# A change to a kernel

A Trainium2 kernel in raw Bass. Each change is traced through the code before it is run; then its result is given, and at the end why.

## The inputs

From the reference program:

~~~python
D_MODEL = 1024
BATCH = 1
SEQ = 512
DEPTH = 2
DEC_BATCH = 1
DEC_SEQ = 64
PAST_LEN = 256
CHUNK = 64
HEAD_DIM = 64
H_A = 4
KV_A = 2
G_A = H_A // KV_A
WINDOW_A = 128
PREV_A = WINDOW_A // CHUNK
H_B = 4
D_B = HEAD_DIM
H_C = 4
PREV_C = 8
WINDOW_C = PREV_C * CHUNK
C_REL_CLIP = 128
T5_BUCKETS = 32
T5_MAX_DIST = 128
T5_HEADS = H_A + H_B
Q_A = H_A * HEAD_DIM
KVW_A = KV_A * HEAD_DIM
W_B = H_B * 2 * D_B
W_C = H_C * HEAD_DIM
IN_COLS = Q_A + 2 * KVW_A + 3 * W_B + 3 * W_C
MIX_WIDTH = H_A * HEAD_DIM + W_B + W_C
D_FF = -(-8 * D_MODEL // (3 * 256)) * 256
QBLOCK = 128
NEG_INF = -1e30
kernel_name = "hybrid_chunk_streaming_encoder_step"
_drawn_inputs = setup_inputs
def setup_inputs(seed: int = 0) -> dict:
    key = jax.random.key(seed)
    ks = jax.random.split(key, 32)
    def nrm(k, shape, s):
        return jax.random.normal(k, shape, jnp.float32) * s
    ra = min(WINDOW_A, PAST_LEN)
    rc = min(WINDOW_C, PAST_LEN)
    return {
        "x_prompt": nrm(ks[0], (BATCH, SEQ, D_MODEL), 1.0),
        "x_sample": nrm(ks[1], (DEC_BATCH, DEC_SEQ, D_MODEL), 1.0),
        "cache_a_k": nrm(ks[2], (DEPTH, DEC_BATCH, ra, KV_A, HEAD_DIM), 1.0),
        "cache_a_v": nrm(ks[3], (DEPTH, DEC_BATCH, ra, KV_A, HEAD_DIM), 1.0),
        "cache_b_k": nrm(ks[4], (DEPTH, DEC_BATCH, PAST_LEN, H_B, 2 * D_B), 1.0),
        "cache_b_v": nrm(ks[5], (DEPTH, DEC_BATCH, PAST_LEN, H_B, 2 * D_B), 1.0),
        "cache_c_k": nrm(ks[6], (DEPTH, DEC_BATCH, rc, H_C, HEAD_DIM), 1.0),
        "cache_c_v": nrm(ks[7], (DEPTH, DEC_BATCH, rc, H_C, HEAD_DIM), 1.0),
        "norm_attn": 1.0 + nrm(ks[8], (DEPTH, D_MODEL), 0.01),
        "w_in": nrm(ks[9], (DEPTH, D_MODEL, IN_COLS), D_MODEL ** -0.5),
        "sinks_a": nrm(ks[10], (DEPTH, H_A), 0.5),
        "lam_q1": nrm(ks[11], (DEPTH, D_B), 0.1),
        "lam_k1": nrm(ks[12], (DEPTH, D_B), 0.1),
        "lam_q2": nrm(ks[13], (DEPTH, D_B), 0.1),
        "lam_k2": nrm(ks[14], (DEPTH, D_B), 0.1),
        "subln_b": 1.0 + nrm(ks[15], (DEPTH, 2 * D_B), 0.01),
        "rel_bias_c": nrm(ks[16], (DEPTH, 2 * C_REL_CLIP + 1, H_C), 0.1),
        "t5_table": nrm(ks[17], (T5_BUCKETS, T5_HEADS), 0.1),
        "w_out": nrm(ks[18], (DEPTH, MIX_WIDTH, D_MODEL), MIX_WIDTH ** -0.5),
        "norm_ffn": 1.0 + nrm(ks[19], (DEPTH, D_MODEL), 0.01),
        "w_gate": nrm(ks[20], (DEPTH, D_MODEL, D_FF), D_MODEL ** -0.5),
        "w_up": nrm(ks[21], (DEPTH, D_MODEL, D_FF), D_MODEL ** -0.5),
        "w_down": nrm(ks[22], (DEPTH, D_FF, D_MODEL), D_FF ** -0.5),
        "norm_final": 1.0 + nrm(ks[23], (D_MODEL,), 0.01),
    }
def setup_inputs(seed=0):
    import zlib
    import numpy as np
    out = dict(_drawn_inputs(seed))
    spreads = {}
    factors = {'norm_attn': 4.429,
     'sinks_a': 64.0,
     'subln_b': 21.597,
     'rel_bias_c': 8.0,
     'norm_ffn': 6.106,
     'norm_final': 195.898,
     'cache_b_k': 8.0,
     'cache_b_v': 8.0}
    for name, (base, spread) in spreads.items():
        noise = np.random.default_rng([zlib.crc32(name.encode()), seed]).standard_normal(out[name].shape)
        drawn = base * np.exp(spread * noise) if base else spread * noise
        out[name] = __import__('jax').numpy.asarray(drawn.astype(out[name].dtype))
    for name, factor in factors.items():
        out[name] = (out[name] * factor).astype(out[name].dtype)
    return out
~~~

## The kernel

This version passes the check below. Parts that the changes do not touch are left out, as marked.

~~~python
from contextlib import ExitStack
import concourse.bass as bass
from concourse import mybir
F32 = mybir.dt.float32
F32R = mybir.dt.float32r
ALU = mybir.AluOpType
ACT = mybir.ActivationFunctionType
AX_X = mybir.AxisListType.X
P = 128
CHUNK = 64
HD = 64
NEG_INF = -1e30
LAM_INIT = [0.2, 0.8 - 0.6 * 2.718281828459045 ** -0.3]
BACK = 384
WIDE = BACK + P
ROW = WIDE + P
UNIT = 8
class Job:
    def __init__(self, kind, head, block):
        self.kind, self.head, self.block = kind, head, block
        self.sample = block == 4
        self.rows = 64 if self.sample else P
# ... lines 23 to 35 left out
def encoder(nc, ins, outs, bias_rows_dram):
    DEPTH, D, _ = ins["w_in"].shape
    S = ins["x_prompt"].shape[1]
    TS = ins["x_sample"].shape[1]
    T = S + TS
    KD = D // P
    FF = ins["w_gate"].shape[2] // P
    NIN = ins["w_in"].shape[2] // P
    H2 = T // 2
    ST = S // P
    assert (S, TS, KD, NIN, FF) == (512, 64, 8, 22, 22)
    DOWN_SIZES = [8, 8, 6]
    IN0, OUT0 = 0, NIN
# ... lines 49 to 51 left out
    SLOTS = 2
    BLOCKS = (3, 2, 4, 1, 0)
    groups = [(i, [Job("A", 2 * i + e, b) for b in BLOCKS for e in range(2)]) for i in range(2)]
    groups += [(6 + i, [Job("C", 2 * i + e, b) for b in BLOCKS for e in range(2)]) for i in range(2)]
    groups += [(2 + h, [Job("B", h, b) for b in BLOCKS]) for h in range(4)]
    jobs = [j for _, js in groups for j in js]
    NJ = len(jobs)
# ... lines 59 to 61 left out
    HEADS = [("A", h) for h in range(4)] + [("C", h) for h in range(4)] + [("B", h) for h in range(4)]
# ... lines 63 to 67 left out
        j.bias = HEADS.index((j.kind, j.head))
# ... lines 69 to 72 left out
    for what in (True, False):
# ... lines 74 to 86 left out
    IN_TILES = [("k", 2, 2), ("qa", 0, 0), ("qa", 1, 1), ("v", 3, None)]
# ... lines 88 to 93 left out
    row_tiles = [p for p, (what, _, _) in enumerate(IN_TILES) if what in "kv"]
    v_tiles = [p for p in row_tiles if IN_TILES[p][0] == "v"]
    k_tiles = [p for p in row_tiles if IN_TILES[p][0] == "k"]
    slots = [[] for _ in range(4 * NIN + 14)]
    slots[0].append(("first",))
# ... lines 99 to 121 stand in the diff
        at = max(at, 4 * v_tile + 6)
        later(at, 7, ("scores", j.n))
        later(at + 1, -1, ("weigh", j.n))
# ... lines 125 to 135 stand in the diff
        slots[s] = [step for _, step in sorted(late[s] + [(0, step) for step in slots[s]], key=lambda x: x[0])]
    plan = [step for slot in slots for step in slot]
# ... lines 138 to 143 stand in the diff
    with ctx:
        used = []
# ... lines 146 to 159 left out
        AC0 = RS0 + TB
        OR0 = AC0 + 2 * TB
# ... lines 162 to 167 stand in the diff
        NPLACE = 11
        MX0 = ACT0 + NPLACE * TB
# ... lines 170 to 188 left out
        sel_t5 = sb_at("sel_t5", [32, ROW], TAB0)
        sel_c = sb_at("sel_c", [P, 2, ROW], TAB0 + ROW * 4)
        rows_t5 = sb_at("rows_t5", [8, ROW], TAB0 + 3 * ROW * 4)
        rows_c = sb_at("rows_c", [4 * DEPTH, ROW], TAB0 + 4 * ROW * 4)
        t5 = sb_at("t5", [32, 8], TAB0 + 5 * ROW * 4)
        rel = sb_at("rel", [P, 2, DEPTH, 4], TAB0 + 5 * ROW * 4 + 64)
        lam_in = sb_at("lam_in", [P, 4, DEPTH, HD], TAB0 + 5 * ROW * 4 + 256)
        lam_pr = sb_at("lam_pr", [P, DEPTH, 2, HD], TAB0 + 5 * ROW * 4 + 256 + 4 * DEPTH * HD * 4)
        gain_rows = sb_at("gain_rows", [(2 * DEPTH + 1) * KD + DEPTH, P],
                          TAB0 + 5 * ROW * 4 + 256 + 6 * DEPTH * HD * 4)
# ... lines 199 to 207 left out
        bias = [sb_at(f"bias{i}", [P, WIDE], BI0 + i * WIDE * 4) for i in range(4)]
# ... lines 209 to 214 left out
        def small(name, shape):
            t = sb_at(name, shape, place[0])
            place[0] = -(-used[-1] // 32) * 32
            return t
        ident = small("ident", [P, P])
        ones = small("ones", [P, P])
        gains = small("gains", [P, (2 * DEPTH + 1) * KD + DEPTH])
        mix_scale = small("mix_scale", [P, DEPTH, KD])
        neg_lam = small("neg_lam", [P, DEPTH])
        lam_s = small("lam_s", [P, DEPTH, 2])
        lam_e = small("lam_e", [P, DEPTH, 2])
# ... lines 226 to 232 stand in the diff
        sink_e = small("sink_e", [P, 20])
        inv = small("inv", [P, NS])
# ... lines 235 to 241 stand in the diff
        bank = [pair[i // 2][:, i % 2, :] for i in range(8)]
        def halves(t):
            return t.rearrange("p (a b) -> p a b", a=2)
        def sem(name):
            return ctx.enter_context(nc.semaphore(name))
        raw_landed = [sem(f"raw_landed{j}") for j in range(SLOTS)]
# ... lines 248 to 269 left out
        copied_dve = sem("copied_dve")
# ... lines 271 to 277 stand in the diff
        mix_hi_ready = sem("mix_hi_ready")
        mix_lo_ready = sem("mix_lo_ready")
        x_ready = sem("x_ready")
        x_hi_ready = sem("x_hi_ready")
# ... lines 282 to 286 left out
        rms_ready = sem("rms_ready")
# ... lines 288 to 294 left out
        ident_landed = sem("ident_landed")
# ... lines 296 to 301 stand in the diff
        gains_turned = sem("gains_turned")
        gains_ready = sem("gains_ready")
        rows5_done = sem("rows5_done")
        rowsc_done = sem("rowsc_done")
        rows_ready = sem("rows_ready")
        bias_a_stored = sem("bias_a_stored")
        bias_stored = sem("bias_stored")
        lam_step = sem("lam_step")
        lam_exp = sem("lam_exp")
        consts_ready = sem("consts_ready")
        k_stored = sem("k_stored")
        v_stored = sem("v_stored")
        cache_stored = sem("cache_stored")
# ... lines 315 to 321 left out
        NORMS = 2
# ... lines 323 to 335 left out
        def _(sp):
# ... lines 337 to 364 left out
            for t in range(5):
# ... lines 366 to 368 left out
                sp.dma_start(dst, y_rows[t][0:P if t < ST else TS, :]).then_inc(y_stored, 16)
            sp.wait_ge(y_stored, 16 * 5)
        LANDS = UNITS // 2 + 1
        def landed(eng, l, j, pos):
            extra = 1 if type(pos) is not int or pos + j > 0 else 0
            eng.wait_ge(raw_landed[j], 16 * (LANDS * l + pos // 2 + 1 + extra))
        @block.gpsimd
# ... lines 376 to 393 stand in the diff
                pool.memset(sq_sum[:], 0.0).then_inc(sq_zeroed, 1)
                pool.wait_ge(sq_zeroed, norm + 1)
                with pool.Fori(0, KD // 2) as i:
                    for j in range(2):
                        pool.wait_ge(sq_ready, KD * norm + 2 * i + j + 1)
                        pool.wait_ge(sq_added, KD * norm + 2 * i + j + 1)
# ... lines 400 to 415 stand in the diff
                pool.wait_ge(bias_landed, 16 * (len(HEADS) * l + 4))
                for h in range(4):
                    pool.memset(bias[h][0:64, 2 * P - 64:2 * P], 8 * NEG_INF).then_inc(bias_ready, 1)
                    pool.memset(bias[h][64:P, 0:64], 8 * NEG_INF).then_inc(bias_ready, 1)
            def load_bias(l, n):
                kind, h = HEADS[n]
# ... lines 422 to 425 left out
            def store_rows(l, p):
# ... lines 427 to 441 left out
                first = out.shape[0] - TS
                pool.dma_start(out[first:first + TS, h0:h1, :],
                               rows[0:TS, ST, :].rearrange("p (h d) -> p h d", h=h1 - h0)).then_inc(stored, 16)
            def layer(l):
                if l:
                    pool.wait_ge(unit_done, UNITS * l + SLOTS)
# ... lines 448 to 456 stand in the diff
                    if step[0] == "scores":
# ... lines 458 to 480 stand in the diff
            pool.wait_ge(v_stored, 16 * 14 * DEPTH)
# ... lines 482 to 498 left out
        def _(act):
            def load_caches(l):
                for rows, name, landed_sem in ((kc_rows, "k", kc_landed), (vc, "v", vc_landed)):
                    act.dma_start(rows[:, 0:P], ins[f"cache_a_{name}"][l, 0].rearrange("p h d -> p (h d)"))\
                        .then_inc(landed_sem, 16)
                    act.dma_start(rows[:, P:9 * P].rearrange("p (r c) -> p r c", r=2),
                                  ins[f"cache_b_{name}"][l, 0].rearrange("(r p) h d -> p r (h d)", p=P))\
                        .then_inc(landed_sem, 16)
# ... lines 507 to 518 stand in the diff
            for n, name in enumerate(("lam_q1", "lam_k1", "lam_q2", "lam_k2")):
# ... lines 520 to 526 stand in the diff
            def split_hi(l, j, pos, n=UNIT):
                landed(act, l, j, pos)
                act.wait_ge(unit_done, UNITS * l + pos + j + 1)
                nc.scalar.activation(w_hi[j][:, 0:n, :], raw[j][:, 0:n, :], ACT.Copy).then_inc(w_hi_ready, 1)
# ... lines 531 to 537 stand in the diff
                    act.wait_ge(sq_added, KD * norm + m)
                nc.scalar.activation(sq[m % 2][:], x[:, m, :], ACT.Square).then_inc(sq_ready, 1)
            def root(norm, src):
                act.wait_ge(sq_total, norm + 1)
                nc.scalar.activation(halves(rstd[:]), src, ACT.Sqrt, bias=eps6[:, 0:1], scale=1.0 / D)\
                    .then_inc(rms_ready, 1)
            act.wait_ge(rows5_done, 2)
            nc.scalar.activation(rows_t5[:, 0:512], bank[4][0:8, :], ACT.Copy, scale=8.0).then_inc(rows_ready, 1)
# ... lines 546 to 563 stand in the diff
                act.wait_ge(shift_ready, NJ * l + j.n + 1)
                for m in range(j.maps):
                    s = j.s0 + m
                    pr = probs[s % NPR]
                    nc.scalar.activation(pr[0:j.rows, 0:j.width], pr[0:j.rows, 0:j.width], ACT.Exp,
                                         bias=shift[0:j.rows, s:s + 1], scale=0.125,
                                         accum_out=total[0:j.rows, s:s + 1]).then_inc(exp_done, 1)
                if j.kind == "A":
                    a = j.n
                    nc.scalar.activation(sink_e[0:j.rows, a:a + 1], sinks8[0:j.rows, l, j.head:j.head + 1], ACT.Exp,
                                         bias=shift[0:j.rows, s:s + 1], scale=0.125).then_inc(sink_done, 1)
# ... lines 575 to 589 left out
            def mix_hi_out(l, g, part):
# ... lines 591 to 593 left out
                nc.scalar.activation(mix_hi[:, m, a:b], bank[7][:, 0:b - a], ACT.Copy,
                                     scale=mix_scale[:, l, m:m + 1]).then_inc(mix_hi_ready, 1)
            def layer(l):
                for step in plan:
                    what, arg = step[0], step[-1] if len(step) == 1 else step[1]
                    if what == "split_hi":
# ... lines 600 to 605 stand in the diff
                        exps(l, jobs[arg])
                    elif what == "turn":
# ... lines 608 to 612 left out
                    elif what == "cache":
                        act.wait_ge(rows_turned, COPIED * l + copied_at[step])
                        k = min(4, 13 - 4 * arg)
                        nc.scalar.copy(kcT[:, 4 * arg:4 * arg + k, :],
                                       bank[7][:, 0:k * P].rearrange("p (t c) -> p t c", c=P)).then_inc(rows_copied, 1)
                    elif what == "rows":
                        act.wait_ge(rows_turned, COPIED * l + copied_at[step])
                        if IN_TILES[arg][0] == "k":
                            n = k_tiles.index(arg)
                            if step[2] == 0 and (l or n):
# ... lines 623 to 645 stand in the diff
                        root(NORMS * l + 1, pair[2][:, :, 0:H2])
                    split_hi(l, 0, GU0 + 2 * f + 2)
# ... lines 648 to 684 left out
            for t in range(5):
                rows = P if t < ST else TS
                act.wait_ge(y_turned, t + 1)
                nc.scalar.activation(y_rows[t][0:rows, 0:D // 2], y_pair(t)[0:rows, 0, :], ACT.Copy,
                                     scale=y_rstd[0:rows, t:t + 1]).then_inc(y_left_ready, 1)
        @block.vector
        def _(dve):
            dve.sem_inc(w_lo_ready, SLOTS)
            dve.wait_ge(x_turned, 1)
            nc.vector.tensor_copy(x[:, :, S:T], bank[0].rearrange("p (k c) -> p k c", c=TS)).then_inc(sample_ready, 1)
            def split_lo(l, j, pos, n=UNIT):
                dve.wait_ge(w_hi_ready, UNITS * l + pos + j + 1)
                nc.vector.tensor_tensor(w_lo[j][:, 0:n, :], raw[j][:, 0:n, :], w_hi[j][:, 0:n, :].bitcast(F32),
                                        ALU.subtract).then_inc(w_lo_ready, 1)
# ... lines 699 to 705 stand in the diff
                dve.wait_ge(rms_ready, norm + 1)
                nc.vector.reciprocal(rstd[:], rstd[:]).then_inc(rstd_ready, 1)
                dve.wait_ge(rstd_ready, norm + 1)
            for m in range(KD):
                dve.wait_ge(x_turned, m + 2)
                nc.vector.tensor_copy(x[:, m, 0:S], bank[m][:]).then_inc(x_ready, 1)
                if m > 0:
                    feed(0, m - 1)
                if m == 1:
                    split_lo(0, 0, IN0)
# ... lines 716 to 722 stand in the diff
                                                   lam_in[:, 2 * n + 1, l, :], 1.0, 0.0, ALU.mult, ALU.add,
# ... lines 724 to 734 stand in the diff
            dve.wait_ge(lam_step, 6 + 4 * DEPTH)
# ... lines 736 to 739 left out
            def proj_out(l, p, h):
                if h == 0:
                    dve.wait_ge(half_done, NIN * l + p + 1)
                else:
                    dve.wait_ge(unit_done, UNITS * l + IN0 + p + SLOTS + 1)
                what, _, where = IN_TILES[p]
                dst = vT[v_tiles.index(p) % 2] if what == "v" else proj[:, where]
                nc.vector.tensor_tensor(dst[:, h * H2:(h + 1) * H2], bank[in_bank(p) + h][:, 0:H2], rstd[:, h * H2:(h + 1) * H2],
                                        ALU.mult).then_inc(proj_ready, 1)
# ... lines 749 to 808 left out
            def mix_lo_out(l, g, part):
# ... lines 810 to 812 left out
                nc.vector.scalar_tensor_tensor(out=mix_lo[:, m, a:b], in0=bank[7][:, 0:b - a],
                                               scalar=mix_scale[:, l, m:m + 1], in1=mix_hi[:, m, a:b].bitcast(F32),
                                               op0=ALU.mult, op1=ALU.subtract).then_inc(mix_lo_ready, 1)
            def x_out(l, norm, m, j, unit, split=True):
                dve.wait_ge(unit_done, UNITS * l + unit + SLOTS + 1)
                nc.vector.tensor_tensor(halves(x[:, m, :]), pair[j][:, :, 0:H2], halves(x[:, m, :]), ALU.add)\
# ... lines 819 to 825 stand in the diff
                    feed(norm, m)
            def layer(l):
                for step in plan:
                    what, arg = step[0], step[-1] if len(step) == 1 else step[1]
                    if what == "split_lo":
# ... lines 831 to 839 stand in the diff
                        if step[2] == 2:
                            proj_out(l, arg, 0)
# ... lines 842 to 854 left out
                    elif what == "norm":
                        o_norm(l, arg)
# ... lines 857 to 867 stand in the diff
                        inverse_root(NORMS * l + 1)
# ... lines 869 to 905 left out
            for t in range(5):
                rows = P if t < ST else TS
                dve.wait_ge(y_turned, t + 1)
                nc.vector.tensor_scalar(y_rows[t][0:rows, D // 2:D], y_pair(t)[0:rows, 1, :], y_rstd[0:rows, t:t + 1],
                                        None, ALU.mult).then_inc(y_right_ready, 1)
        @block.tensor
        def _(pe):
# ... lines 913 to 919 stand in the diff
                nc.tensor.matmul(bank[4 + n][0:8, 0:b - a], t5[:], sel_t5[:, a:b], start=True, stop=True)\
                    .then_inc(rows5_done, 1)
            pe.wait_ge(x_landed[ST], 16)
# ... lines 923 to 927 left out
            pe.wait_ge(rows_ready, 2)
            for t in range(ST):
                pe.wait_ge(x_landed[t], 16)
                for k in range(KD):
                    if t == 0 and k == 0:
                        pe.wait_ge(sample_ready, 1)
                    mm = nc.tensor.transpose(bank[k][:, t * P:(t + 1) * P], x_rows[:, t, k * P:(k + 1) * P], ident[:])
# ... lines 935 to 942 stand in the diff
                                              rel[:, h].rearrange("p l h -> p (l h)"), sel_c[:, h, a:b],
                                              start=h == 0, stop=h == 1)
                    mm.then_inc(rowsc_done, 1)
# ... lines 946 to 956 left out
            def unit_ready(l, pos):
# ... lines 958 to 964 stand in the diff
                mm.then_inc(sq_total, 1)
# ... lines 966 to 973 left out
            def scores(l, j):
# ... lines 975 to 1011 left out
                v_tile = {"A": 0, "B": 3 + j.head, "C": 1 + j.head // 2}[j.kind]
                c_new = {"A": HD * (j.head // 2), "B": 0, "C": HD * (j.head % 2)}[j.kind]
                pe.wait_ge(rows_copied, COPIED * l + copied_at["rows", v_tiles[v_tile], 1])
# ... lines 1015 to 1022 left out
                                          start=n == 0, stop=n == len(j.keys) - 1)
                mm.then_inc(pv_done, 1)
# ... lines 1025 to 1030 stand in the diff
                else:
                    pe.wait_ge(rows_copied, COPIED * l + copied_at[last])
            def mix_turn(l, step):
                _, g, part = step
                if groups[g][1][0].kind == "B":
                    pe.wait_ge(o_normed, 4 * l + groups[g][1][0].head + 1)
# ... lines 1037 to 1059 left out
            KC_ORDER += [P + 4 * P * r + P * h for h in range(4) for r in range(2)]
            def cache_turn(l, step):
# ... lines 1062 to 1069 stand in the diff
            def in_product(p, k, h):
                j = p % 2
# ... lines 1072 to 1077 left out
            def first_tiles(l):
                LAG = 3
                unit_ready(l, IN0)
                for k in range(KD + LAG):
                    if k < KD:
                        pe.wait_ge(x_lo_ready, KD * NORMS * l + k + 1)
                        for h in range(2):
# ... lines 1085 to 1090 stand in the diff
            def quarter(l, p, c):
                h = c // 2
                if c == 0:
                    unit_ready(l, IN0 + p)
                if p > 2 and c % 2 == 0:
                    pe.wait_ge(proj_ready, 2 * NIN * l + (h + 1 if p == 3 else 2 * p - 1 + h))
                for k in range(4 * (c % 2), 4 * (c % 2) + 4):
                    in_product(p, k, h)
            def out_tile(l, m, k, first, last):
                for wt, xt in ((w_hi[m], mix_hi), (w_hi[m], mix_lo), (w_lo[m], mix_hi)):
                    for h in range(2):
                        mm = nc.tensor.matmul(pair[m][:, h, 0:H2], wt[:, k, :], xt[:, k, h * H2:(h + 1) * H2],
                                              start=first and wt is w_hi[m] and xt is mix_hi,
                                              stop=last and wt is w_lo[m])
                if last:
                    mm.then_inc(unit_done, 1)
            def layer(l):
                for step in plan:
# ... lines 1109 to 1122 stand in the diff
                            unit_ready(l, OUT0 + m)
                            if m == 0:
                                pe.wait_ge(proj_ready, 2 * NIN * (l + 1))
# ... lines 1126 to 1140 left out
                    elif what == "rows":
                        rows_turn(l, step)
# ... lines 1143 to 1150 stand in the diff
                        pe.wait_ge(x_ready, KD * (NORMS * l + 1) + m - 3)
                    times(pair[m % 4], m % 2, 0, KD, mix_hi, mix_lo, 0, True, True)
                def gu_step(f, i, first):
                    for j in range(2):
                        unit_ready(l, GU0 + 2 * f + j)
                        if first == 0:
                            pe.wait_ge(x_ready, KD * (NORMS * l + 2) - 2)
# ... lines 1158 to 1227 left out
    rel = np.arange(ROW - 1) - (BACK + P - 1)
# ... lines 1229 to 1231 left out
    sel_t5 = np.zeros((32, ROW), np.float32)
    sel_t5[bucket, np.arange(ROW - 1)] = 1
    entry = np.clip(-rel, -128, 128) + 128 - 1
    sel_c = np.zeros((256, ROW), np.float32)
# ... lines 1236 to 1242 left out
    arrays, ins, outs = {}, {}, {}
# ... lines 1244 to 1246 left out
        ins[name] = nc.dram_tensor(f"in_{name}", a.shape, mybir.dt.from_np(a.dtype), kind="ExternalInput").ap()
    for name, shape in OUTPUTS.items():
        outs[name] = nc.dram_tensor(f"out_{name}", shape, F32, kind="ExternalOutput").ap()
# ... lines 1250 to 1253 left out
~~~

## The check

Each version is built for the chip and then run in the instruction-level simulator with its race detector on. The run must end, and the outputs must be finite and agree with the reference within bounds. A version can fail by a data race, a semaphore race, a deadlock, NaN or inf, wrong values, a read of memory that it has not written, or a refusal by the build. The simulator fills memory that was never written with NaN and refuses most reads of bytes that still belong to an earlier tile.

## Change 1, to the kernel above

~~~diff
--- before.py
+++ after.py
@@ -99,23 +99,30 @@
     for s in range(8, 4 * NIN):
         slots[s].append(("quarter", s // 4, s % 4))
     OUT_ORDER = [m for m, _ in groups[:-1]]
-    early = [(m, n) for m in range(2) for n in range(len(OUT_ORDER))]
-    for i, (m, n) in enumerate(early):
-        slots[4 * NIN + i].append(("out", m, n))
+    SECOND = 4
+    for n in range(len(OUT_ORDER)):
+        slots[4 * NIN + n].append(("out", 0, n))
+    for n in range(SECOND):
+        slots[4 * NIN + len(OUT_ORDER) + 1 + n].append(("out", 1, n))
     late = {}
     def later(s, order, step):
         late.setdefault(s, []).append((order, step))
-    later(0, 8, ("split_hi", 2))
-    later(0, 9, ("split_lo", 2))
-    for p in range(2, NIN):
+    slots[0] += [("split_hi", 2), ("split_lo", 2), ("sums",), ("split_hi", 3), ("split_lo", 3), ("first_out", 1)]
+    for p in range(3, NIN):
         later(4 * p, 8, ("split_hi", p + 1))
         later(4 * p + 1, 9, ("split_lo", p + 1))
-    later(9, 0, ("sums",))
+    taken = set()
+    def shared_later(s, order, step):
+        while s in taken:
+            s += 1
+        taken.add(s)
+        later(s, order, step)
+        return s
+    for p in row_tiles:
+        s = shared_later(max(4 * p + 5, 9), 5, ("rows", p, 0))
+        shared_later(s + 1, 5, ("rows", p, 1))
     for n in range(4):
-        later(11 + n, 6, ("cache", n))
-    for p in row_tiles:
-        later(max(4 * p + 5, 15), 5, ("rows", p, 0))
-        later(max(4 * p + 6, 16), 5, ("rows", p, 1))
+        shared_later(11 + n, 6, ("cache", n))
     at = 0
     for j in jobs:
         v_tile = v_tiles[{"A": 0, "C": 1 + j.head // 2, "B": 3 + j.head}[j.kind]]
@@ -125,11 +132,13 @@
         later(at + 2, 1, ("turn", j.n))
         later(at + 3, 2, ("values", j.n))
         if j is groups[j.group][1][-1]:
-            more = 0 if j.n == NJ - 1 else 1
+            s = at + 4
             if j.kind == "B":
-                later(at + 4 + more, 3, ("norm", j.group))
-            later(at + 6 + more, 4, ("mix", j.group, 0))
-            later(at + 7 + more, 4, ("mix", j.group, 1))
+                later(s, 3, ("norm_root", j.group))
+                s += 1 if j.n == NJ - 1 else 2
+                later(s, 3, ("norm", j.group))
+            s = shared_later(s + 1, 4, ("mix", j.group, 0))
+            shared_later(s + 1, 4, ("mix", j.group, 1))
         at += 1
     slots += [[] for _ in range(max(late) + 1 - len(slots))]
     for s in late:
@@ -138,6 +147,10 @@
     shared = [step for step in plan if step[0] in ("rows", "cache", "mix")]
     before = dict(zip(shared[1:], shared))
     copied_at = {step: n + 1 for n, step in enumerate(x for x in shared if x[0] != "mix")}
+    for j in jobs:
+        v_tile = v_tiles[{"A": 0, "C": 1 + j.head // 2, "B": 3 + j.head}[j.kind]]
+        assert plan.index(("rows", v_tile, 1)) < plan.index(("values", j.n))
+    assert plan.index(("cache", 3)) < plan.index(("scores", 0))
     mixed_at = {step: n + 1 for n, step in enumerate(x for x in shared if x[0] == "mix")}
     COPIED = len(copied_at)
     ctx = ExitStack()
@@ -162,6 +175,8 @@
         PR0 = OR0 + 5 * P * 4
         NPR, NPT = 5, 2
         SM0 = PR0 + NPR * WIDE * 4
+        def gain_column(norm, k):
+            return 2 * DEPTH * KD + k if norm == 2 * DEPTH else (norm % 2 * DEPTH + norm // 2) * KD + k
         x = sb_at("x", [P, KD, T], X0)
         ff_hi = sb_at("ff_hi", [P, FF, T], ACT0, F32R)
         ff_lo = sb_at("ff_lo", [P, FF, T], ACT0 + FF * TB, F32R)
@@ -226,7 +241,6 @@
         sinks = small("sinks", [P, DEPTH, 4])
         sinks8 = small("sinks8", [P, DEPTH, 4])
         eps6 = small("eps6", [P, 1])
-        half = small("half", [P, 5])
         top = small("top", [P, NS])
         shift = small("shift", [P, NS])
         total = small("total", [P, NS])
@@ -235,7 +249,6 @@
         ratio = small("ratio", [P, 20])
         y_rstd = small("y_rstd", [P, 5])
         o_sq = small("o_sq", [P, 20])
-        o_ms = small("o_ms", [P, 20])
         o_rs = small("o_rs", [P, 20])
         assert BASE + max(used) <= nc.sbuf_usable_end, (BASE + max(used), nc.sbuf_usable_end)
         pair = [ctx.enter_context(nc.psum_tensor(f"pair{i}", [P, 2, 512], F32)) for i in range(4)]
@@ -271,7 +284,6 @@
         pv_done = sem("pv_done")
         o_ready = sem("o_ready")
         o_sq_ready = sem("o_sq_ready")
-        o_ms_ready = sem("o_ms_ready")
         o_rs_ready = sem("o_rs_ready")
         o_normed = sem("o_normed")
         mix_turned = sem("mix_turned")
@@ -296,6 +308,7 @@
         x_landed = [sem(f"x_landed{t}") for t in range(5)]
         small_landed = sem("small_landed")
         t5_landed = sem("t5_landed")
+        c_landed = sem("c_landed")
         tables_landed = sem("tables_landed")
         x_turned = sem("x_turned")
         sample_ready = sem("sample_ready")
@@ -376,18 +389,13 @@
         def _(pool):
             pool.memset(ones[:], 1.0).then_inc(consts_ready, 1)
             pool.memset(eps6[:], 1e-6).then_inc(consts_ready, 1)
-            pool.memset(half[:], -0.5).then_inc(consts_ready, 1)
             pool.memset(o_sq[:], 0.0).then_inc(consts_ready, 1)
             pool.memset(mix_scale[:], 1.0).then_inc(consts_ready, 1)
+            pool.dma_start(t5[:], ins["t5_table"]).then_inc(t5_landed, 16)
+            pool.dma_start(sel_t5[:], ins["sel_t5"]).then_inc(t5_landed, 16)
             for l in range(DEPTH):
-                pool.dma_start(gain_rows[2 * l * KD:(2 * l + 1) * KD, :],
-                               ins["norm_attn"][l].rearrange("(k p) -> k p", p=P)).then_inc(small_landed, 16)
-                pool.dma_start(gain_rows[(2 * l + 1) * KD:(2 * l + 2) * KD, :],
-                               ins["norm_ffn"][l].rearrange("(k p) -> k p", p=P)).then_inc(small_landed, 16)
-            pool.dma_start(gain_rows[2 * DEPTH * KD:(2 * DEPTH + 1) * KD, :],
-                           ins["norm_final"].rearrange("(k p) -> k p", p=P)).then_inc(small_landed, 16)
-            pool.dma_start(gain_rows[(2 * DEPTH + 1) * KD:(2 * DEPTH + 1) * KD + DEPTH, :],
-                           ins["subln_b"]).then_inc(small_landed, 16)
+                pool.dma_start(rel[:, :, l, :], ins["rel_bias_c"][l, 1:2 * P + 1].rearrange("(a p) h -> p a h", p=P))\
+                    .then_inc(c_landed, 16)
             def squares(norm, first_wait):
                 if first_wait is not None:
                     pool.wait_ge(sq_total, first_wait)
@@ -400,16 +408,18 @@
                         pool.tensor_tensor(sq_sum[:], sq_sum[:], sq[j][:], ALU.add).then_inc(sq_added, 1)
                 pool.wait_ge(sq_added, KD * (norm + 1) + 1)
             pool.sem_inc(sq_added, 1)
+            def store_bias_rows(first, rows, stored):
+                for i in range(0, 4, 2):
+                    pool.dma_start(bias_rows_dram[first + i:first + i + 2],
+                                   rows[i:i + 2].unsqueeze(1).broadcast_to([2, P, ROW])).then_inc(stored, 16)
             pool.wait_ge(rows_ready, 2)
-            pool.wait_ge(x_landed[ST - 1], 16)
-            pool.dma_start(bias_rows_dram[0:4], rows_t5[0:4].unsqueeze(1).broadcast_to([4, P, ROW]))\
-                .then_inc(bias_a_stored, 16)
+            pool.wait_ge(raw_landed[0], 16)
+            store_bias_rows(0, rows_t5[0:4], bias_a_stored)
+            pool.dma_start(sel_c[:], ins["sel_c"].rearrange("a p r -> p a r")).then_inc(c_landed, 16)
             squares(0, None)
-            pool.dma_start(bias_rows_dram[4:8], rows_t5[4:8].unsqueeze(1).broadcast_to([4, P, ROW]))\
-                .then_inc(bias_stored, 16)
             flat = bias_rows_dram.rearrange("i p r -> i (p r)")
             skewed = flat[:, P - 1:P - 1 + P * (ROW - 1)].rearrange("i (p c) -> i p c", c=ROW - 1)
-            pool.wait_ge(bias_a_stored, 16)
+            pool.wait_ge(bias_a_stored, 32)
             def load_biases_a(l):
                 for h in range(4):
                     pool.dma_start(bias[h][:, 0:2 * P], skewed[h, :, BACK - P:WIDE]).then_inc(bias_landed, 16)
@@ -448,9 +458,9 @@
                 load_biases_a(l)
                 if l == 0:
                     pool.wait_ge(rows_ready, 4)
-                    pool.dma_start(bias_rows_dram[8:8 + 4 * DEPTH],
-                                   rows_c[:].unsqueeze(1).broadcast_to([4 * DEPTH, P, ROW])).then_inc(bias_stored, 16)
-                    pool.wait_ge(bias_stored, 32)
+                    for m in range(DEPTH):
+                        store_bias_rows(8 + 4 * m, rows_c[4 * m:4 * m + 4], bias_stored)
+                    store_bias_rows(4, rows_t5[4:8], bias_stored)
                 for step in plan:
                     if step[0] == "rows" and step[2] == 1:
                         store_rows(l, step[1])
@@ -458,23 +468,24 @@
                         j = jobs[step[1]]
                         if bias_used[j.bias] == j.s0 + j.maps and j.bias + 4 < len(HEADS):
                             pool.wait_ge(biased, NS * l + bias_used[j.bias])
+                            if l == 0 and j.bias == 0:
+                                pool.wait_ge(bias_stored, 32 * (DEPTH + 1))
                             load_bias(l, j.bias + 4)
-                    if step[0] == "norm":
+                    if step[0] == "norm_root":
                         h = groups[step[1]][1][0].head
                         a, b = 5 * h, 5 * h + 5
                         pool.wait_ge(o_sq_ready, NB * l + b)
-                        pool.tensor_scalar(o_ms[:, a:b], o_sq[:, a:b], 1.0 / P, 1e-5, ALU.mult, ALU.add)\
-                            .then_inc(o_ms_ready, 1)
-                        pool.wait_ge(o_ms_ready, 4 * l + h + 1)
-                        pool.tensor_tensor(o_rs[:, a:b], o_ms[:, a:b], half[:], ALU.pow).then_inc(o_rs_ready, 1)
+                        pool.tensor_scalar(o_rs[:, a:b], o_sq[:, a:b], 1e-5 * P, -0.5, ALU.add, ALU.pow)\
+                            .then_inc(o_rs_ready, 1)
+                if l == 0:
+                    for which in ("k", "v"):
+                        pool.dma_start(outs[f"sample_a_{which}"][:, 0, 0:64], ins[f"cache_a_{which}"][:, 0, 64:128])\
+                            .then_inc(cache_stored, 16)
+                        pool.dma_start(outs[f"sample_c_{which}"][:, 0, 0:192], ins[f"cache_c_{which}"][:, 0, 64:256])\
+                            .then_inc(cache_stored, 16)
                 pool.wait_ge(mix_turned, 2 * NG * (l + 1))
                 squares(NORMS * l + 1, NORMS * l + 1)
                 squares(NORMS * l + 2, NORMS * l + 2)
-            for which in ("k", "v"):
-                pool.dma_start(outs[f"sample_a_{which}"][:, 0, 0:64], ins[f"cache_a_{which}"][:, 0, 64:128])\
-                    .then_inc(cache_stored, 16)
-                pool.dma_start(outs[f"sample_c_{which}"][:, 0, 0:192], ins[f"cache_c_{which}"][:, 0, 64:256])\
-                    .then_inc(cache_stored, 16)
             layers(pool, layer)
             pool.wait_ge(cache_stored, 64)
             pool.wait_ge(k_stored, 16 * 14 * DEPTH)
@@ -507,12 +518,14 @@
                     act.dma_start(rows[:, 9 * P:13 * P].rearrange("p (r c) -> p r c", r=2),
                                   ins[f"cache_c_{name}"][l, 0].rearrange("(r p) h d -> p r (h d)", p=P))\
                         .then_inc(landed_sem, 16)
-            act.dma_start(t5[:], ins["t5_table"]).then_inc(t5_landed, 16)
-            act.dma_start(sel_t5[:], ins["sel_t5"]).then_inc(t5_landed, 16)
-            act.dma_start(sel_c[:], ins["sel_c"].rearrange("a p r -> p a r")).then_inc(tables_landed, 16)
-            for l in range(DEPTH):
-                act.dma_start(rel[:, :, l, :], ins["rel_bias_c"][l, 1:2 * P + 1].rearrange("(a p) h -> p a h", p=P))\
-                    .then_inc(tables_landed, 16)
+            act.dma_start(gain_rows[0:DEPTH * KD, :], ins["norm_attn"].rearrange("l (k p) -> (l k) p", p=P))\
+                .then_inc(small_landed, 16)
+            act.dma_start(gain_rows[DEPTH * KD:2 * DEPTH * KD, :], ins["norm_ffn"].rearrange("l (k p) -> (l k) p", p=P))\
+                .then_inc(small_landed, 16)
+            act.dma_start(gain_rows[2 * DEPTH * KD:(2 * DEPTH + 1) * KD, :],
+                          ins["norm_final"].rearrange("(k p) -> k p", p=P)).then_inc(small_landed, 16)
+            act.dma_start(gain_rows[(2 * DEPTH + 1) * KD:(2 * DEPTH + 1) * KD + DEPTH, :],
+                          ins["subln_b"]).then_inc(small_landed, 16)
             act.dma_start(sinks[:].rearrange("p l h -> p (l h)"),
                           ins["sinks_a"].rearrange("l h -> (l h)").unsqueeze(0).broadcast_to([P, 4 * DEPTH]))\
                 .then_inc(tables_landed, 16)
@@ -520,7 +533,6 @@
                 act.dma_start(lam_in[:, n].rearrange("p l d -> p (l d)"),
                               ins[name].rearrange("l d -> (l d)").unsqueeze(0).broadcast_to([P, DEPTH * HD]))\
                     .then_inc(tables_landed, 16)
-            load_caches(0)
             act.wait_ge(gains_turned, 1)
             nc.scalar.activation(gains[:], bank[7][:, 0:(2 * DEPTH + 1) * KD + DEPTH], ACT.Copy)\
                 .then_inc(gains_ready, 1)
@@ -531,7 +543,7 @@
             def feed(norm, m):
                 act.wait_ge(x_ready, KD * norm + m + 1)
                 nc.scalar.activation(xg_hi[:, m, :], x[:, m, :], ACT.Copy,
-                                     scale=gains[:, norm * KD + m:norm * KD + m + 1]).then_inc(x_hi_ready, 1)
+                                     scale=gains[:, gain_column(norm, m):gain_column(norm, m) + 1]).then_inc(x_hi_ready, 1)
                 squares(norm, m)
             def squares(norm, m):
                 if KD * norm + m > 0:
@@ -546,18 +558,14 @@
             nc.scalar.activation(rows_t5[:, 512:ROW], bank[5][0:8, 0:ROW - 512], ACT.Copy, scale=8.0)\
                 .then_inc(rows_ready, 1)
             act.wait_ge(gains_ready, 1)
-            act.wait_ge(consts_ready, 5)
+            act.wait_ge(consts_ready, 4)
             for m in range(KD):
                 feed(0, m)
                 if m == 0:
                     split_hi(0, 0, IN0)
                 if m == 2:
                     split_hi(0, 1, IN0)
-            act.wait_ge(rowsc_done, 2)
-            nc.scalar.activation(rows_c[:, 0:512], bank[6][0:4 * DEPTH, :], ACT.Copy, scale=8.0)\
-                .then_inc(rows_ready, 1)
-            nc.scalar.activation(rows_c[:, 512:ROW], bank[7][0:4 * DEPTH, 0:ROW - 512], ACT.Copy, scale=8.0)\
-                .then_inc(rows_ready, 1)
+            load_caches(0)
             act.wait_ge(lam_step, 4)
             nc.scalar.activation(lam_e[:], lam_s[:], ACT.Exp).then_inc(lam_exp, 1)
             def exps(l, j):
@@ -600,6 +608,12 @@
                         split_hi(l, arg % 2, arg // 2 * 2)
                     elif what == "sums":
                         root(NORMS * l, pair[3][:, :, 0:H2])
+                    elif what == "quarter" and l == 0 and step[1:] == (2, 1):
+                        act.wait_ge(rowsc_done, 2)
+                        nc.scalar.activation(rows_c[:, 0:512], bank[6][0:4 * DEPTH, :], ACT.Copy, scale=8.0)\
+                            .then_inc(rows_ready, 1)
+                        nc.scalar.activation(rows_c[:, 512:ROW], bank[7][0:4 * DEPTH, 0:ROW - 512], ACT.Copy,
+                                             scale=8.0).then_inc(rows_ready, 1)
                     elif what == "out" and step[1:] == (0, 0):
                         split_hi(l, 1, OUT0)
                     elif what == "scores":
@@ -623,23 +637,19 @@
                                 act.wait_ge(k_stored, 16 * (14 * l + 2 * n))
                             dst = k_rows
                         else:
-                            if l == 0 and step[2] == 0 and arg == v_tiles[0]:
-                                act.wait_ge(bias_a_stored, 16)
-                                act.wait_ge(bias_stored, 32)
+                            if l == 0 and step[2] == 0 and arg == v_tiles[1]:
+                                act.wait_ge(bias_a_stored, 32)
+                                act.wait_ge(bias_stored, 32 * (DEPTH + 1))
                             dst = v_rows[:, v_tiles.index(arg)]
                         if step[2] == 0:
                             nc.scalar.copy(dst[:, 0:ST, :], bank[7].rearrange("p (t c) -> p t c", c=P))\
                                 .then_inc(rows_copied, 1)
                         else:
                             nc.scalar.copy(dst[0:TS, ST, :], bank[7][0:TS, 0:P]).then_inc(rows_copied, 1)
-                def out_step(i, j):
-                    if j == 1:
-                        split_hi(l, 0, OUT0 + 2 * i + 2)
-                    elif i > 0:
-                        split_hi(l, 1, OUT0 + 2 * i)
-                    feed(NORMS * l + 1, 2 * i + j)
                 for m in range(KD):
-                    out_step(m // 2, m % 2)
+                    if m < KD - 1:
+                        split_hi(l, m % 2, OUT0 + 2 + m // 2 * 2)
+                    feed(NORMS * l + 1, m)
                 def gu_step(f, i, last=False):
                     split_hi(l, 1, GU0 + 2 * f)
                     if f is first_f:
@@ -699,7 +709,7 @@
             def feed(norm, m):
                 dve.wait_ge(x_hi_ready, KD * norm + m + 1)
                 nc.vector.scalar_tensor_tensor(out=xg_lo[:, m, :], in0=x[:, m, :],
-                                               scalar=gains[:, norm * KD + m:norm * KD + m + 1],
+                                               scalar=gains[:, gain_column(norm, m):gain_column(norm, m) + 1],
                                                in1=xg_hi[:, m, :].bitcast(F32), op0=ALU.mult, op1=ALU.subtract)\
                     .then_inc(x_lo_ready, 1)
             def inverse_root(norm):
@@ -716,7 +726,7 @@
                 if m == 3:
                     split_lo(0, 1, IN0)
             feed(0, KD - 1)
-            dve.wait_ge(tables_landed, 16 * (6 + DEPTH))
+            dve.wait_ge(tables_landed, 16 * 5)
             for l in range(DEPTH):
                 for n in range(2):
                     nc.vector.tensor_tensor_reduce(lam_pr[:, l, n, :], lam_in[:, 2 * n, l, :],
@@ -724,11 +734,12 @@
                                                    lam_s[:, l, n:n + 1]).then_inc(lam_step, 1)
             nc.vector.tensor_scalar(sinks8[:], sinks[:], 8.0, None, ALU.mult).then_inc(lam_step, 1)
             dve.wait_ge(gains_ready, 1)
-            dve.wait_ge(consts_ready, 5)
+            dve.wait_ge(consts_ready, 4)
             for l in range(DEPTH):
                 c = (2 * DEPTH + 1) * KD + l
                 for h in range(4):
-                    nc.vector.tensor_scalar(mix_scale[:, l, 2 + h:3 + h], gains[:, c:c + 1], 1.0 - LAM_INIT[l], None,
+                    nc.vector.tensor_scalar(mix_scale[:, l, 2 + h:3 + h], gains[:, c:c + 1],
+                                            (1.0 - LAM_INIT[l]) * P ** 0.5, None,
                                             ALU.mult).then_inc(lam_step, 1)
             dve.wait_ge(lam_exp, 1)
             nc.vector.tensor_tensor(neg_lam[:], lam_e[:, :, 1], lam_e[:, :, 0], ALU.subtract).then_inc(lam_step, 1)
@@ -819,7 +830,7 @@
                     .then_inc(x_ready, 1)
                 if norm == NORMS * DEPTH:
                     dve.wait_ge(x_ready, KD * norm + m + 1)
-                    c = KD * norm + m
+                    c = gain_column(norm, m)
                     nc.vector.tensor_scalar(yT[:, m, :], x[:, m, :], gains[:, c:c + 1], None, ALU.mult)\
                         .then_inc(y_ready, 1)
                 elif split:
@@ -831,9 +842,11 @@
                         split_lo(l, arg % 2, arg // 2 * 2)
                     elif what == "sums":
                         inverse_root(NORMS * l)
-                        for p in range(2):
-                            for h in range(2):
-                                proj_out(l, p, h)
+                        for h in range(2):
+                            proj_out(l, 0, h)
+                    elif what == "first_out":
+                        for h in range(2):
+                            proj_out(l, arg, h)
                     elif what == "quarter":
                         if step[2] == 0 and arg > 2:
                             proj_out(l, arg - 1, 1)
@@ -857,11 +870,10 @@
                     elif what == "mix":
                         mix_lo_out(l, arg, step[2])
                 for m in range(KD):
-                    if m % 2:
-                        split_lo(l, 0, OUT0 + m + 1)
-                    elif m:
-                        split_lo(l, 1, OUT0 + m)
-                    x_out(l, NORMS * l + 1, m, m % 4, OUT0 + m)
+                    x_out(l, NORMS * l + 1, m, m % 4, OUT0 + m, False)
+                    if m < KD - 1:
+                        split_lo(l, m % 2, OUT0 + 2 + m // 2 * 2)
+                    feed(NORMS * l + 1, m)
                 def gu_step(f, i, first=False):
                     split_lo(l, 1, GU0 + 2 * f)
                     if first:
@@ -913,7 +925,7 @@
             pe.sem_inc(unit_done, SLOTS)
             pe.wait_ge(ident_landed, 16)
             NGR = (2 * DEPTH + 1) * KD + DEPTH
-            pe.wait_ge(small_landed, 16 * (2 * DEPTH + 2))
+            pe.wait_ge(small_landed, 16 * 4)
             nc.tensor.transpose(bank[7][:, 0:NGR], gain_rows[:], ident[0:NGR, 0:NGR]).then_inc(gains_turned, 1)
             pe.wait_ge(t5_landed, 32)
             for n, (a, b) in enumerate(((0, 512), (512, ROW))):
@@ -935,8 +947,8 @@
                     if t == ST - 1:
                         mm.then_inc(x_turned, 1)
             def rows_of_c():
-                pe.wait_ge(tables_landed, 16 * (6 + DEPTH))
-                pe.wait_ge(x_ready, KD)
+                pe.wait_ge(c_landed, 16 * (DEPTH + 1))
+                pe.wait_ge(rms_ready, 1)
                 for n, (a, b) in enumerate(((0, 512), (512, ROW))):
                     for h in range(2):
                         mm = nc.tensor.matmul(bank[6 + n][0:4 * DEPTH, 0:b - a],
@@ -958,7 +970,7 @@
                 pe.wait_ge(w_lo_ready, UNITS * l + pos + SLOTS + 1)
             def norm_sums(norm, acc):
                 pe.wait_ge(sq_added, KD * norm + KD + 1)
-                pe.wait_ge(consts_ready, 5)
+                pe.wait_ge(consts_ready, 4)
                 for h in range(2):
                     mm = nc.tensor.matmul(acc[:, h, 0:H2], ones[:], sq_sum[:, h * H2:(h + 1) * H2],
                                           start=True, stop=True)
@@ -1025,6 +1037,8 @@
             def bank7_free(l, step):
                 last = before.get(step)
                 if last is None:
+                    pe.wait_ge(rms_ready, NORMS * l + 1)
+                    pe.wait_ge(rows_ready, 4)
                     return
                 if last[0] == "mix":
                     pe.wait_ge(mix_lo_ready, 2 * NG * l + mixed_at[last])
@@ -1062,8 +1076,6 @@
                 n = step[1]
                 pe.wait_ge(kc_landed, 48 * (l + 1))
                 bank7_free(l, step)
-                if n == 0:
-                    pe.wait_ge(rms_ready, NORMS * l + 1)
                 for i, c in enumerate(KC_ORDER[4 * n:4 * n + 4]):
                     mm = nc.tensor.transpose(bank[7][:, i * P:(i + 1) * P], kc_rows[:, c:c + P], ident[:])
                 mm.then_inc(rows_turned, 1)
@@ -1085,6 +1097,10 @@
                             in_product(0, k, h)
                     if k == LAG:
                         unit_ready(l, IN0 + 1)
+                    if k == KD + LAG - 1:
+                        if l == 0:
+                            pe.wait_ge(x_ready, KD)
+                        norm_sums(NORMS * l, pair[3])
                     if k >= LAG:
                         for h in range(2):
                             in_product(1, k - LAG, h)
@@ -1109,14 +1125,10 @@
                     what, arg = step[0], step[-1] if len(step) == 1 else step[1]
                     if what == "first":
                         first_tiles(l)
-                        if l == 0:
-                            rows_of_c()
-                    elif what == "sums":
-                        if l == 0:
-                            pe.wait_ge(rows_ready, 4)
-                        norm_sums(NORMS * l, pair[3])
                     elif what == "quarter":
                         quarter(l, arg, step[2])
+                        if l == 0 and step[1:] == (2, 1):
+                            rows_of_c()
                     elif what == "out":
                         m, n = step[1:]
                         if n == 0:
@@ -1143,8 +1155,10 @@
                     elif what == "cache":
                         cache_turn(l, step)
                 pe.wait_ge(mix_lo_ready, 2 * NG * (l + 1))
-                for m in range(2):
-                    out_tile(l, m, groups[-1][0], False, True)
+                out_tile(l, 0, groups[-1][0], False, True)
+                for k in OUT_ORDER[SECOND:]:
+                    out_tile(l, 1, k, False, False)
+                out_tile(l, 1, groups[-1][0], False, True)
                 for m in range(2, KD):
                     unit_ready(l, OUT0 + m)
                     if m >= 4:
~~~

### Trace

1. Hunks in order.
- Plan: `out` steps of tile 1 shrink to four; `sums` and `split_*` 3 move to slot 0, where `split_*` 2 already stood; `shared_later` gives rows, cache and mix steps separate slots; `first_out` and `norm_root` are new; two asserts.
- `gain_column` added; `half`, `o_ms`, `o_ms_ready` removed; `c_landed` added.
- Pool: four const memsets; t5, sel_t5, rel and sel_c loads move to it; bias-row stores are split in pairs; power fused; cache copies move into layer 0.
- Act: gain loads, later `load_caches(0)`, `rows_c` copies at quarter (2,1), table waits moved to `v_tiles[1]`, out loop rewritten.
- DVE: `first_out`, out loop, `tables_landed` 80, `mix_scale` factor.
- PE: `norm_sums` inside `first_tiles`, `rows_of_c` after quarter (2,1), `bank7_free` first case, tail of out tile 1.

2. Constant counts. Pool increments `consts_ready` for ones, eps6, o_sq and mix_scale: 4, and the printed waits ask for 4. `small_landed`: attn, ffn, final, subln give 64, and PE waits 16*4. `t5_landed` 32 is unchanged. `c_landed`: two rel loads and one sel_c give 48 = 16*(DEPTH+1). `tables_landed`: sinks and four lambdas give 80. `lam_step`: 4+1+8+1 = 14 = 6+4*2. Every wait asks for the full sum, so each completed count means all bytes landed.

3. Gains layout. Rows are attn l0 0-7, attn l1 8-15, ffn 16-31, final 32-39, subln 40-41. `gain_column`: norm 0 gives 0, norm 1 gives (2+0)*8 = 16, norm 2 gives 8, norm 3 gives 24, norm 4 gives 32. `c = (2 * DEPTH + 1) * KD + l` is 40 or 41. All agree.

4. Head norm. New `o_rs = (o_sq + 128e-5)^-0.5`. The old value was (o_sq/128 + 1e-5)^-0.5, which is sqrt(128) times the new one. `mix_scale` gets `P ** 0.5` for columns 2-5, the B tiles. Both mix halves read it, so the product is unchanged. `o_sq` was zeroed, so sample rows 64-127 give a finite power. The operands are SBUF fp32 on Pool; no PSUM is involved. `o_rs_ready` still rises once per head.

5. Bias stores. `store_bias_rows(0, ...)` loops i = 0, 2: two DMAs, 32, matching `bias_a_stored, 32`. `bias_stored`: C rows 2 x 2 DMAs, t5[4:8] 2 DMAs, total 96 = 32*(DEPTH+1). Can load_bias(0,4) read DRAM before it is stored? The first trigger is a last use of bias 0; group 0 alternates heads 0 and 1, so bias 0 ends before bias 1, and the wait of 96 stands before that load. Closed.

6. Are the table bytes overwritten early? ROW*4 = 2560 bytes, equal to one v_rows tile (5*128*4). The v_rows address is in lines left out. With its base at TAB0, tile 0 covers only `sel_t5`, read by PE before `rows5_done`, which Act awaited. Tile 1 starts on sel_c, and Act has by then passed `rowsc_done`, 2 and both store waits. `lam_in` is covered by `lam_step, 4`; gain_rows by `gains_turned`. The base itself cannot be checked here; the move of exactly one tile fits it.

7. PE in slot 0. k runs 0..10, LAG 3. At k = 7 tile 0 finishes. At k = 10 `norm_sums(NORMS*l, pair[3])` waits `x_ready` 8 in layer 0 and `sq_added` 9. Banks 6 and 7 held transposed x; DVE has read them by x_ready 8. In layer 1, `x_lo_ready` up to 24 has been awaited by k = 7, after DVE's last read of pair[3]. Pool's squares depend on Act's feeds only, not on this PE point, so no cycle.

8. Act and DVE in slot 0. Act: split_hi 2 needs unit_done 3, given by unit 0 plus SLOTS; root needs sq_total, issued before tile 1's last product; split_hi 3 needs unit_done 4, given when tile 1 ends. DVE: split_lo 2, inverse_root, proj_out(0), split_lo 3, proj_out(1). proj_ready order stays 0h0, 0h1, 1h0, 1h1, then 2h0, so `h+1 if p == 3` still names tile 0's halves. The loop from p = 3 adds split 4 at slots 12 and 13, so no unit is skipped or doubled.

9. rows_of_c. Slot 9: quarter (2,1), then rows (0,0) with order 5. PE issues the C matmuls after `c_landed` 48 and `rms_ready` 1, so Act has finished reading banks 6 and 7. Act at its own quarter (2,1) waits `rowsc_done` 2 and copies, raising rows_ready to 4. PE's rows (0,0) goes through `bank7_free` with `last is None` and waits 4. Pool issues sel_c before squares(0), after rows_ready 2 and raw_landed 16, neither of which depends on this point. No cycle. In layer 1 rms_ready 3 guards bank 7.

10. Shared chain. rows 0 take 9 and 10, cache 11-14, rows 3 take 17 and 18. First scores is at slot 18, order 7, after cache. Counts come from plan order, and the asserts cover rows against values. `norm_root` precedes `norm` and both precede mix.

11. Can an `out` step precede its mix? B head 2 normally mixes at at+7 and at+8, as before; only collisions push it later. out(0,6) is at slot 94. With v-tile rows possibly at slots 85-90, a push of a few slots is conceivable; the exact tile list is left out. Sixty jobs from slot 18 put the last near 77 unless floors raise it, which leaves a few slots of margin.

12. Out phase. Tile 1 does n = 0..3 at slots 96-99, inside 102. PE then does `OUT_ORDER[4:]`, three tiles, then the last with stop: 8 products, start once. Act splits OUT0+2..OUT0+8 for m = 0..6, seven units as before. DVE does x_out(m), split_lo of unit OUT0+2+m, feed(m). The split needs unit OUT0+m done, which x_out awaited. Act's feed needs x_ready, which DVE raises before its split; DVE's feed waits x_hi_ready. PE for m = 4 waits x_ready of m = 0. No cycle.

13. Pool drops the `x_landed` wait; the stores read only rows_t5, guarded by rows_ready 2. Moved cache copies are DRAM to DRAM, four DMAs, 64 matched at the end. `load_caches(0)` moves later, and its readers wait kc_landed or vc_landed.

14. Weighing: no printed line yields a fault. The riskiest new access is Act's write of v_rows tile 0 without the store waits, supported by the 2560-byte match with sel_t5 and by `rows5_done`; next is the slot margin of step 11. A pass is forecast, with a data race as the main alternative.

Verdict before the run: it passes the check (chance of passing: 77 in 100).

### Result

The version was refused by the build.

~~~text
AssertionError: tensor_scalar on nc.gpsimd: op0=add and op1=pow must each be one of bypass, add, subtract, mult, max, min, is_equal, is_gt, is_ge, is_le, is_lt, the Pool engine's TENSOR_SCALAR op set (neuron-cc: NCC_IXCG966 "Instruction engine check failed (Pool)"; a bit-vector op pair is a Vector-engine-only form there, NCC_IBIR766). not_equal and the bit-vector ops run on nc.vector.tensor_scalar; divide, pow, mod and abs_max on neither engine's tensor_scalar
  line 388, in encoder: @block.gpsimd
  line 489, in _: layers(pool, layer)
  line 347, in layers: body(l)
  line 478, in layer: pool.tensor_scalar(o_rs[:, a:b], o_sq[:, a:b], 1e-5 * P, -0.5, ALU.add, ALU.pow)\
~~~

## Trying a fix

The build refuses `pool.tensor_scalar(o_rs[:, a:b], o_sq[:, a:b], 1e-5 * P, -0.5, ALU.add, ALU.pow)`. The message allows `add` as op0 but not `pow` as op1 in the Pool engine's TENSOR_SCALAR set, and says that no engine's `tensor_scalar` takes `pow`. Step 4 of the trace checked the arithmetic, the dtype and the memory, but not the operation. The change's fusion of the add and the power set it off. The version before it raised with `tensor_tensor` against `half` on Pool and passed. The repair tried here supplies that two-operand power, its exponent tile, a sum tile and a semaphore between the two instructions. The exponent's memset makes `consts_ready` five again. Only the add needs `tensor_scalar`; its constant `1e-5 * P` still matches the factor `P ** 0.5` in `mix_scale`, so that saving stays.

~~~diff
--- before.py
+++ after.py
@@ -242,4 +242,5 @@
         sinks8 = small("sinks8", [P, DEPTH, 4])
         eps6 = small("eps6", [P, 1])
+        half = small("half", [P, 5])
         top = small("top", [P, NS])
         shift = small("shift", [P, NS])
@@ -250,4 +251,5 @@
         y_rstd = small("y_rstd", [P, 5])
         o_sq = small("o_sq", [P, 20])
+        o_ms = small("o_ms", [P, 20])
         o_rs = small("o_rs", [P, 20])
         assert BASE + max(used) <= nc.sbuf_usable_end, (BASE + max(used), nc.sbuf_usable_end)
@@ -285,4 +287,5 @@
         o_ready = sem("o_ready")
         o_sq_ready = sem("o_sq_ready")
+        o_ms_ready = sem("o_ms_ready")
         o_rs_ready = sem("o_rs_ready")
         o_normed = sem("o_normed")
@@ -390,4 +393,5 @@
             pool.memset(ones[:], 1.0).then_inc(consts_ready, 1)
             pool.memset(eps6[:], 1e-6).then_inc(consts_ready, 1)
+            pool.memset(half[:], -0.5).then_inc(consts_ready, 1)
             pool.memset(o_sq[:], 0.0).then_inc(consts_ready, 1)
             pool.memset(mix_scale[:], 1.0).then_inc(consts_ready, 1)
@@ -476,6 +480,8 @@
                         a, b = 5 * h, 5 * h + 5
                         pool.wait_ge(o_sq_ready, NB * l + b)
-                        pool.tensor_scalar(o_rs[:, a:b], o_sq[:, a:b], 1e-5 * P, -0.5, ALU.add, ALU.pow)\
-                            .then_inc(o_rs_ready, 1)
+                        pool.tensor_scalar(o_ms[:, a:b], o_sq[:, a:b], 1e-5 * P, None, ALU.add)\
+                            .then_inc(o_ms_ready, 1)
+                        pool.wait_ge(o_ms_ready, 4 * l + h + 1)
+                        pool.tensor_tensor(o_rs[:, a:b], o_ms[:, a:b], half[:], ALU.pow).then_inc(o_rs_ready, 1)
                 if l == 0:
                     for which in ("k", "v"):
@@ -559,5 +565,5 @@
                 .then_inc(rows_ready, 1)
             act.wait_ge(gains_ready, 1)
-            act.wait_ge(consts_ready, 4)
+            act.wait_ge(consts_ready, 5)
             for m in range(KD):
                 feed(0, m)
@@ -735,5 +741,5 @@
             nc.vector.tensor_scalar(sinks8[:], sinks[:], 8.0, None, ALU.mult).then_inc(lam_step, 1)
             dve.wait_ge(gains_ready, 1)
-            dve.wait_ge(consts_ready, 4)
+            dve.wait_ge(consts_ready, 5)
             for l in range(DEPTH):
                 c = (2 * DEPTH + 1) * KD + l
@@ -971,5 +977,5 @@
             def norm_sums(norm, acc):
                 pe.wait_ge(sq_added, KD * norm + KD + 1)
-                pe.wait_ge(consts_ready, 4)
+                pe.wait_ge(consts_ready, 5)
                 for h in range(2):
                     mm = nc.tensor.matmul(acc[:, h, 0:H2], ones[:], sq_sum[:, h * H2:(h + 1) * H2],
~~~

The power returns to the instruction form that passed before, and the remaining `tensor_scalar` holds only `add`. All three printed waits match the five memsets, and `o_rs_ready` still rises once a head. The two small tiles fitted earlier; one semaphore more than in the passing version is needed. The refusal stopped the build early, so a race or a slot collision in the rest of the change may have been hidden. A pass is likelier than not. Chance of passing: 76 in 100.

The patched version passed the check.

The run confirms that the build accepts the add and the power as two instructions, that five `consts_ready` increments match the waits, and that keeping `P ** 0.5` with the constant `1e-5 * P` gives values within bounds; the patched version was not run on a chip. The patch cures the fault for the check. It gives up only the fused head-norm power, with the tiles and the semaphore that the fusion had saved.

## Why change 1 failed

The message supplies the deciding rule: each op of a `tensor_scalar` on Pool must be in that instruction's own set, and the build tests this whatever the shapes, waits and values are. Before the change, the lines were protected because `tensor_scalar` carried only `ALU.mult, ALU.add`, while `ALU.pow` ran in a `tensor_tensor`, a form to which this set does not apply.

On a chip. The build refuses this version, so no program exists and nothing reaches a chip.

The trace in hindsight. Step 4 went wrong. It reached the faulty instruction and showed that the new formula and `P ** 0.5` cancel, then settled legality with "The operands are SBUF fp32 on Pool; no PSUM is involved." That tests operands and memory, and assumes that Pool's `tensor_scalar` takes `pow`.

The printed code gave a reason to ask: the old lines kept a five-column tile of -0.5 and a separate `tensor_tensor` for the power. That is a hint, not proof; the op set itself appears only in the message. Step 14 then ranked the `v_rows` overlap and the slot margin as the main risks and left the new op pair out; its "no printed line yields a fault" is false, since the refused line is printed in the diff.

Two smaller statements are also too wide. Step 2 says that every wait asks for the full sum, but `act.wait_ge(lam_step, 4)` asks for only four; those four are the Vector engine's first increments, from the reductions that write `lam_s`. Step 7 says that Pool's squares depend on Act's feeds only, but after norm 0 they also wait `sq_total` for the norm before. That sum is an earlier one, so the point about the cycle is not changed.

The algebra of step 4, which the patched version still uses, the recounts of steps 3, 5 and 12 and the 2560 bytes of step 6 hold. The count of four `consts_ready` increments in step 2 was right for the version traced; the patched version has five. The doubts in steps 6 and 11 concern code that the patched version keeps, and its run met no fault there.

To carry over. When a change gives a `tensor_scalar` a new ALU op, as this fusion of two Pool instructions did, check each op against the set that this instruction accepts on that engine, apart from operands and algebra; `pow` accepted in `tensor_tensor` does not make it legal in `tensor_scalar`.
